# A change to a kernel

A Trainium2 kernel in raw Bass. Each change is traced through the code before it is run; then its result is given, and at the end why.

## The inputs

From the reference program:

~~~python
D_MODEL = 1024
BATCH = 1
SEQ = 512
DEPTH = 1
DEC_BATCH = 8
DEC_SEQ = 1
PAST_LEN = 256
PAGE_SIZE = 128
HEAD_DIM = 64
N_HEADS_A = 8
N_HEADS_B = 8
N_IDX_HEADS = 8
IDX_DIM = 64
TOPK_MAX = 256
D_FF = 4 * D_MODEL
Q_BLOCK = 128
FORGET_BIAS = 2.0
EPS = 1e-6
MASK_VALUE = -1e30
WIDTH_A = N_HEADS_A * HEAD_DIM
WIDTH_B = N_HEADS_B * HEAD_DIM
IN_SIZES = (WIDTH_A, WIDTH_A, WIDTH_A, WIDTH_B, WIDTH_B, WIDTH_B, N_IDX_HEADS * IDX_DIM, IDX_DIM, N_IDX_HEADS, N_HEADS_B, D_MODEL, D_MODEL)
D_IN = 3 * WIDTH_A + 3 * WIDTH_B + N_IDX_HEADS * IDX_DIM + IDX_DIM + N_IDX_HEADS + N_HEADS_B + 2 * D_MODEL
kernel_name = 'hybrid_dsa_fox_decode_step'
~~~

The reference program's inputs, by name, type and shape:

~~~text
x_prompt: float32 [1, 512, 1024]
x_sample: float32 [8, 1, 1024]
cache_k_a: float32 [1, 20, 128, 8, 64]
cache_v_a: float32 [1, 20, 128, 8, 64]
cache_k_idx: float32 [1, 20, 128, 64]
cache_k_b: float32 [1, 20, 128, 8, 64]
cache_v_b: float32 [1, 20, 128, 8, 64]
cache_logf_b: float32 [1, 20, 128, 8]
page_table: int32 [8, 2]
c_prompt: float32 [1, 1024]
c_sample: float32 [8, 1024]
w_ada: float32 [1, 1024, 6144]
b_ada: float32 [1, 6144]
g_norm1: float32 [1, 1024]
w_in: float32 [1, 1024, 5712]
b_forget: float32 [1, 8]
g_qa: float32 [1, 64]
g_ka: float32 [1, 64]
g_qb: float32 [1, 64]
g_kb: float32 [1, 64]
w_o_a: float32 [1, 512, 1024]
w_o_b: float32 [1, 512, 1024]
w_out: float32 [1, 1024, 1024]
g_norm2: float32 [1, 1024]
w_up: float32 [1, 1024, 4096]
w_down: float32 [1, 4096, 1024]
~~~

## The kernel

This version passes the check below. Parts that the changes do not touch are left out, as marked.

~~~python
from contextlib import ExitStack
import numpy as np
import concourse.bass as bass
from concourse import mybir
ALU = mybir.AluOpType
ACT = mybir.ActivationFunctionType
F32 = mybir.dt.float32
F32R = mybir.dt.float32r
I32 = mybir.dt.int32
AX_X = mybir.AxisListType.X
P = 128
DM = 1024
SEQ = 512
# ... lines 14 to 19 left out
NCH = DM // P
QB = SEQ // P
# ... lines 22 to 25 left out
TOPK_P = 128
# ... lines 27 to 45 left out
ADA_BLOCKS = 4
# ... lines 47 to 96 left out
def layer(nc, a):
    ctx = ExitStack()
    with ctx:
        def sem(name):
            return ctx.enter_context(nc.semaphore(name))
# ... lines 102 to 203 left out
        vbuf = [sb(f"vbuf{j}", [P, NPAGE, SEQ], F32, v_at)[0]
                for j, v_at in enumerate((dist_at, dist_at + 4096, at, at + 4096, at + 8192, kv0_at, place["at"], place["at"] + 4096))]
# ... lines 206 to 216 left out
        y_stok, _, at2 = sb("y_stok", [NS, DM], F32, at2)
        assert at2 <= nc.sbuf_usable_end, (at2, nc.sbuf_usable_end)
        ada, _, e1 = sb("ada", [P, ADA_BLOCKS, NCH, SEQ], F32, o_at)
        x_tok, _, e1 = sb("x_tok", [P, QB, DM], F32, e1)
        x_stok, _, e1 = sb("x_stok", [NS, DM], F32, e1)
        cond, _, e1 = sb("cond", [9, DM], F32, e1)
        vec_rows, _, e1 = sb("vec_rows", [64, P], F32, e1)
        sig, _, e1 = sb("sig", [P, NCH * 9], F32, e1)
        cond_t, _, e1 = sb("cond_t", [P, NCH, 32], F32, e1)
        fold, _, e1 = sb("fold", [P, 9], F32, e1)
        nsm0, _, e1 = sb("nsm0", [P, NCH, NS], F32, e1)
        ms0, _, e1 = sb("ms0", [P, 8], F32, e1)
        rs0, _, e1 = sb("rs0", [P, 8], F32, e1)
        assert e1 <= pt_at, (e1, pt_at)
        w_hi3, _, w3_at = sb("w_hi3", [P, NCH, P], F32R, w3_at)
        w_lo3, _, w3_at = sb("w_lo3", [P, NCH, P], F32R, w3_at)
        assert w3_at <= fd_at, (w3_at, fd_at)
        xn = sb("xn", [P, NCH, T], F32, h_lo_at)[0]
        squares = sb("squares", [P, QB + 1, DM], F32, h_hi_at)[0]
        rs_diag = sb("rs_diag", [P, QB + 1, P], F32, h_hi_at)[0]
        rs_all = sb("rs_all", [P, T], F32, h_hi_at + 4 * T * 4)[0]
        mod_row, _, e1 = sb("mod_row", [P, 2, SEQ], F32, ts_at)
        cond_p, _, e2 = sb("cond_p", [P, NCH, 32], F32, ts_at + 2048)
        fold_p, _, e2 = sb("fold_p", [P, 9], F32, e2)
        assert e2 <= e1
        part = [sb(f"part{j}", [P, 2, SEQ], F32, at)[0] for j, at in enumerate((pad_at, padb_at, padb_at + 4096, e1))]
        nrm0, _, e1 = sb("nrm0", [P, 2, SEQ], F32, e1)
        assert e1 <= ts_end
        rs_diag2, _, e1 = sb("rs_diag2", [P, QB + 1, P], F32, base + 25376)
        nacc, _, e1 = sb("nacc", [P, T], F32, e1)
        nrm, _, e1 = sb("nrm", [P, 2, T], F32, e1)
        nsm, _, e1 = sb("nsm", [P, NCH, NS], F32, e1)
        del e1
        zsm, _, e2 = sb("zsm", [P, T], F32, base)
        assert e2 <= base + 4096
        lf, _, e2 = sb("lf", [P, 4, T], F32, fd_at)
        assert e2 <= fd_at + 5 * 4 * SEQ
        bank = [ctx.enter_context(nc.psum_tensor(f"bank{i}", [P, SEQ], F32)) for i in range(8)]
        negf_d = nc.dram_tensor("negf_d", (H, SEQ), F32).ap()
        q_d = nc.dram_tensor("q_d", (2, NS, SEQ), F32).ap()
        wi_d = nc.dram_tensor("wi_d", (NS, H), F32).ap()
        small_landed = sem("small_landed")
        c_landed = sem("c_landed")
        x_landed = [sem("x_landed0"), sem("x_landed1")]
        xs_landed = sem("xs_landed")
        ada_landed = [sem(f"ada_landed{i}") for i in range(ADA_BLOCKS)]
        sq_act = sem("sq_act")
        sq_dve = sem("sq_dve")
        rs0_ready = sem("rs0_ready")
        diag_ready = sem("diag_ready")
        rs_spread = sem("rs_spread")
        rs_all_ready = sem("rs_all_ready")
        xn_dve = sem("xn_dve")
        xs_dve = sem("xs_dve")
        raw_landed = [sem(f"raw_landed{i}") for i in range(RAW)]
        fbc_landed = [sem("fbc_landed0"), sem("fbc_landed1")]
        consts = sem("consts")
        zeroed = sem("zeroed")
        vec_done = sem("vec_done")
        vec_ready = sem("vec_ready")
        cond_ready = sem("cond_ready")
        xt_done = sem("xt_done")
        xt_act = sem("xt_act")
        xt_dve = sem("xt_dve")
        sq_ready = sem("sq_ready")
        sq_used = sem("sq_used")
        ms_ready = sem("ms_ready")
        rs_ready = sem("rs_ready")
        sums_done = sem("sums_done")
        diag2_ready = sem("diag2_ready")
        rs_spread2 = sem("rs_spread2")
        cond_kept = sem("cond_kept")
        part_landed = [sem(f"part_landed{i}") for i in range(4)]
        part_used = sem("part_used")
        mod_done = sem("mod_done")
        mod_row_ready = sem("mod_row_ready")
        mod_turned = sem("mod_turned")
        mod_ready = sem("mod_ready")
        nf_ready = sem("nf_ready")
        scaled_ready = sem("scaled_ready")
        up_hi = sem("up_hi")
        up_lo = sem("up_lo")
        h_hi_ready = sem("h_hi_ready")
        h_lo_ready = sem("h_lo_ready")
        hi_ready = sem("hi_ready")
        lo_ready = sem("lo_ready")
        proj_done = sem("proj_done")
        act_evac = sem("act_evac")
        xs_ready = sem("xs_ready")
        dve_evac = sem("dve_evac")
        tok_done = sem("tok_done")
# ... lines 308 to 389 left out
        ada_v = a["w_ada"][0].rearrange("(k p) n -> p k n", p=P)
# ... lines 391 to 413 left out
        n_pool = a["cache_k_a"].shape[1]
        wup_v = a["w_up"][0].rearrange("(k p) n -> p k n", p=P)
        wdn_v = a["w_down"][0].rearrange("(k p) n -> p k n", p=P)
        sel_at = [0, 0, 256, 640]
        def width(qb):
            return (qb + 1) * P
        ITERATIONS = [(p, s) for p in range(N_PAIRS + 1) for s in range(SLOTS)] + [(N_PAIRS + 1, s) for s in range(5)]
        N_UNITS = N_PAIRS * 2 * QB
        SAMPLE_POWERS = [(5, 7), (6, 1), (8, 2), (8, 4)]
        K_BACK = 6
        def parts(i):
            s = split_slot(i)
            if s == 4:
                return w_hi3[:, :, :], w_lo3[:, :, :]
            if s > 4:
                return kept_hi[:, (s - 5) % N_KEPT], kept_lo[:, (s - 5) % N_KEPT]
            return w_hi[:, s], w_lo[:, s]
        def unit_slope(U):
            m, c = pair_mixer(U // 8)
            return SLOPES[2 * c + U % 2] if m else 1.0
        def half_bank(b, half):
            return bank[b][:, 0:CUT[half + 1] - CUT[half]]
        def os_bank():
            return bank[6][:, 256:256 + 8 * NS].rearrange("p (c m b) -> p m c b", c=4, m=2)
        def out_bank(j):
            return bank[j % 2 + 4 * (j // 2 % 2)]
        def wait_product(engine, n):
            if n in POOL_KEYS:
                engine.wait_ge(prod_pool, POOL_KEYS.index(n) + 1)
            else:
                engine.wait_ge(prod_dve, DVE_KEYS.index(n) + 1)
        def wait_keys(engine, n):
            engine.wait_ge(kv_landed[n % 3], 16 * NPAGE * (n // 3 + 1))
            engine.wait_ge(qbc_landed[n % 2], 16 * (n // 2 + 1))
        block = ctx.enter_context(nc.Block())
        @block.sync
        def _(sp):
            def small(dst, src):
                sp.dma_start(dst, src).then_inc(small_landed, 16)
            x_p = a["x_prompt"][0].rearrange("(t p) n -> p t n", p=P)
            for g in range(2):
# ... lines 455 to 461 stand in the diff
                if i >= RAW:
                    sp.wait_ge(lo_ready, i - RAW + 1)
                for dst, src in tile_dmas(i):
                    sp.dma_start(dst, src).then_inc(raw_landed[i % RAW], 16)
# ... lines 466 to 473 stand in the diff
                small(g_col[64 * half:64 * half + 64, 0:1], a["g_qb"][0].rearrange("(d o) -> d o", o=1))
                small(g_col[64 * half:64 * half + 64, 1:2], a["g_qa"][0].rearrange("(d o) -> d o", o=1))
                small(g_col[64 * half:64 * half + 64, 2:3], a["g_kb"][0].rearrange("(d o) -> d o", o=1))
                small(g_col[64 * half:64 * half + 64, 3:4], a["g_ka"][0].rearrange("(d o) -> d o", o=1))
            small(gk_row[:, 0, :], a["g_kb"][0].partition_broadcast(P))
            small(gk_row[:, 1, :], a["g_ka"][0].partition_broadcast(P))
            small(bforget[ROW_FL:ROW_FL + H, :], a["b_forget"][0].rearrange("(d o) -> d o", o=1))
            small(gq_row[:, 0, :], a["g_qb"][0].partition_broadcast(NS))
            small(gq_row[:, 1, :], a["g_qa"][0].partition_broadcast(NS))
            sp.dma_start(page_row[:, :], a["page_table"].rearrange("(o b) n -> o (b n)", o=1)).then_inc(pages_landed, 16)
            load(3)
            sp.wait_ge(pages_landed, 16)
            pages = [sp.value_load(page_row[0:1, i:i + 1], min_val=0, max_val=n_pool - 1) for i in range(NS * NPAGE)]
            for i in range(RAW, T_PAIR + 2 + RAW - 1):
                load(i)
            def load_part(h):
                if h >= 2:
                    sp.wait_ge(part_used, h - 1)
                n = ADA_BLOCKS + h // 2
                for j in range(2 * h, 2 * h + 2):
                    if j == 3:
                        sp.wait_ge(cond_kept, 1)
                    sp.dma_start(part[j % 4][:, :, :], ada_v[:, 2 * (j % 4):2 * (j % 4) + 2, n * SEQ:(n + 1) * SEQ]).then_inc(part_landed[j % 4], 16)
            load_part(0)
            load_part(1)
            sp.wait_ge(negf_ready, 1)
            sp.dma_start(negf_d, lf[ROW_FL:ROW_FL + H, 1, 0:SEQ]).then_inc(negf_stored, 16)
            sp.wait_ge(smt_ready, 1)
            smt = abias[:, :].rearrange("p (t c) -> p t c", t=QB)
            sp.dma_start(a["k_idx_p"][0, 0].rearrange("(t p) d -> p t d", p=P), smt[:, :, 0:HD]).then_inc(stored, 16)
            sp.dma_start(a["logf_p"][0, 0].rearrange("(t p) d -> p t d", p=P), smt[:, :, ROW_FL:ROW_FL + H]).then_inc(stored, 16)
            sp.dma_start(a["k_idx_s"][0, :, 0, :], sm_tok_s[:, 0:HD]).then_inc(stored, 16)
            sp.dma_start(a["logf_s"][0, :, 0, :], sm_tok_s[:, ROW_FL:ROW_FL + H]).then_inc(stored, 16)
            sp.wait_ge(negf_stored, 16)
            def load_index_page(i):
                for dup in range(2):
                    sp.dma_start(ki_pg[:, i, dup, :], a["cache_k_idx"][0, bass.ds(pages[i], 1)].rearrange("o p d -> p (o d)"))\
                        .then_inc(kip_landed, 16)
                sp.dma_start(lfp[:, i % 2, H * (i // 2):H * (i // 2) + H],
                             a["cache_logf_b"][0, bass.ds(pages[i], 1)].rearrange("o p d -> p (o d)")).then_inc(lfp_landed, 16)
            def query_store(m):
# ... lines 515 to 642 left out
        def _(pool):
# ... lines 644 to 704 left out
            def rest_w(i):
                pool.wait_ge(lo_ready, i)
                pool.wait_ge(hi_ready, i + 1)
                pool.tensor_tensor(parts(i)[1], raw[:, i % RAW], parts(i)[0].bitcast(F32), ALU.subtract).then_inc(lo_ready, 1)
# ... lines 709 to 714 left out
                    .then_inc(prod_pool, 1)
            for p, s in ITERATIONS:
                if s == 0 and 1 <= p <= 5:
                    pool.wait_ge(masks_made, min(2 * p, 9))
                if p:
                    for i in split_at(p, s):
                        rest_w(i)
                if p < N_PAIRS and s in (2, 4):
                    power(2 * p + s // 2 - 1)
                if p == 0 and s in (3, 5, 7):
                    qb = s // 2
                    pool.wait_ge(idx_sum, H * qb)
                    o = sel_at[qb] + qb * P
                    pool.affine_select(out=sel[:, o:o + P], in_=sel[:, o:o + P], compare_op=ALU.is_ge, fill=MASK,
                                       base=0, pattern=[[-1, P]], channel_multiplier=1).then_inc(sel_ready, 1)
                if (p, s) == (5, 5):
                    pool.wait_ge(lg_ready, 8 * 4)
                    pool.iota(dist_s[:, :], pattern=[[1, L]], base=-PAST, channel_multiplier=0, allow_small_or_imprecise_dtypes=True)\
                        .then_inc(s_consts, 1)
                if (p, s) in SAMPLE_POWERS:
                    sample_power(SAMPLE_POWERS.index((p, s)))
                if (p, s) in POOL_KEYS_AT:
                    product(POOL_KEYS[POOL_KEYS_AT.index((p, s))])
            pool.wait_ge(prod_dve, len(DVE_KEYS) - 1)
            pool.wait_ge(pv_done, N_UNITS // 2)
            pool.memset(ptz[:, :, :], 0.0).then_inc(s_consts, 1)
            for half in range(2):
                pool.wait_ge(ms_ready, half + 1)
                pool.tensor_tensor(rs8[:, :], ms8[:, :], neghalf[:, :], ALU.pow).then_inc(rs_ready, 1)
        @block.tensor
        def _(pe):
            mm, tr = nc.tensor.matmul, nc.tensor.transpose
            def warm(n, bk=3):
                for _ in range(n):
                    mm(bank[bk][:, 0:P], ident[:, :], ident[:, :], start=True, stop=True)
            def turn_x(j, ts=range(QB)):
                if ts[0] == 0:
                    if j >= 4:
                        pe.wait_ge([xt_act, xt_dve][j % 2], (j - 4) // 2 + 1)
                for t in ts:
                    last = tr(bank[X_BANK[j]][:, t * P:(t + 1) * P], x_tok[:, t, j * P:(j + 1) * P], ident[:, :])
# ... lines 756 to 770 stand in the diff
                    pe.wait_ge(mod_ready, u)
                for q in range(4):
                    last = mm(bank[7][:, 192 + 36 * u + 9 * q:192 + 36 * u + 9 * q + 9], mod_row[:, u % 2, q * P:(q + 1) * P], fold[:, :],
                              start=True, stop=True)
                last.then_inc(mod_turned, 1)
            pe.wait_ge(consts, 1)
            warm(20)
            pe.wait_ge(x_landed[0], 16)
            for j in range(4):
                turn_x(j, range(2))
            warm(8)
            pe.wait_ge(c_landed, 16 * 5)
            tr(bank[7][:, 0:64], vec_rows[:, :], ident[0:64, 0:64])
            for j in range(NCH):
                last = tr(bank[7][:, 64 + 9 * j:73 + 9 * j], cond[:, j * P:(j + 1) * P], ident[0:9, 0:9])
            last.then_inc(vec_done, 1)
            pe.wait_ge(xs_landed, 16)
            pe.wait_ge(x_landed[1], 16)
            for j in range(4):
                turn_x(j, range(2, QB))
# ... lines 791 to 810 stand in the diff
                if half:
                    last = mm(bank[2][0:NS, col + QB:col + QB + 1], src[:, SEQ:T], ones[:, 0:1], start=True, stop=True)
                return last
            def norm_sums(half):
                pe.wait_ge(sq_used, (NCH - 2) * (half + 1))
                token_sums(half, nacc[:, :], 0)
                pe.wait_ge(sq_ready, NCH * (half + 1))
                token_sums(half, nrm[:, (NCH - 1) % 2, :], 8).then_inc(sums_done, 1)
            def spread_roots(half):
                pe.wait_ge(diag2_ready, half + 1)
                for t in range(2 * half, 2 * half + 2):
                    last = mm(bank[3][:, t * P:(t + 1) * P], ones[:, :], rs_diag2[:, t, :], start=True, stop=True)
                if half:
                    last = mm(bank[6][:, 0:NS], ones[0:NS, :], rs_diag2[0:NS, QB, 0:NS], start=True, stop=True)
                last.then_inc(rs_spread2, 1)
            def half_tile(i, half, out, ks=range(NCH), src=(h_hi, h_lo), k0=0, first=True, last=True):
                cols = slice(CUT[half], CUT[half + 1])
                hi, lo = parts(i)
                for k in ks:
                    x_h, x_l = src[0][:, k0 + k, cols], src[1][:, k0 + k, cols]
                    mm(out, hi[:, k, :], x_h, start=first and k == ks[0], stop=False)
                    mm(out, hi[:, k, :], x_l, start=False, stop=False)
                    end = mm(out, lo[:, k, :], x_h, start=False, stop=last and k == ks[-1])
                return end
            def first_tiles():
                def chunk(tile_, k):
                    pe.wait_ge(h_lo_ready, k + 2)
                    for half in range(2):
# ... lines 839 to 855 stand in the diff
                warm(6)
                for k in range(4, NCH):
                    pe.wait_ge(h_lo_ready, k + 2 + k // 4)
                    for tile_ in range(2):
                        for half in range(2):
                            last = half_tile(tile_, half, half_bank(half + 4 * par(tile_), half), ks=[k], first=False, last=k == NCH - 1)
                            if k == NCH - 1:
                                last.then_inc(proj_done, 1)
            def project(i, half, ks=range(NCH)):
                if ks[0] == 0:
                    if half == 0:
                        pe.wait_ge(hi_ready, i + 1)
                        pe.wait_ge(lo_ready, i + 1)
                    if i >= 1:
                        before = i - 1 if par(i - 1) == par(i) else i - 2
                        pe.wait_ge(act_evac, act_evac_value(before, half))
                end = half_tile(i, half, half_bank(half + 4 * par(i), half), ks, first=ks[0] == 0, last=ks[-1] == NCH - 1)
                if ks[-1] == NCH - 1:
                    end.then_inc(proj_done, 1)
            def mod_part(h):
                p = ADA_AT[h][0]
                if h == 0:
                    pe.wait_ge(smt_ready, 1)
                    pe.wait_ge(cond_kept, 1)
                elif h % 2 == 0:
                    pe.wait_ge(mod_ready, ADA_BLOCKS + h // 2)
                    pe.wait_ge(back_read, 2 * p)
                    before = sum(at[0] < p for at in SIDE)
                    if before:
                        pe.wait_ge(side_read, before)
                for j in range(2 * h, 2 * h + 2):
                    pe.wait_ge(part_landed[j % 4], 16 * (j // 4 + 1))
                    for r in range(2):
                        k = 2 * (j % 4) + r
                        last = mm(bank[3][32 * (k % 4):32 * (k % 4) + 32, :], cond_p[:, k, :], part[j % 4][:, r, :], start=k < 4, stop=k >= 4)
                last.then_inc(part_used, 1)
            def mod_turn_part(n):
                pe.wait_ge(mod_row_ready, ADA_BLOCKS + n + 1)
                for q in range(4):
                    last = mm(bank[3][:, 9 * q:9 * q + 9], mod_row[:, 0, q * P:(q + 1) * P], fold_p[:, :], start=True, stop=True)
                last.then_inc(mod_turned, 1)
            def unit(U):
                return U // 8, U % 2, U % 8 // 2
            def scores(U):
# ... lines 900 to 904 left out
                for hh in range(2):
                    rows = slice(64 * hh, 64 * hh + 64)
# ... lines 907 to 916 left out
            def values(U):
# ... lines 918 to 923 left out
                for kb in range(qb + 1):
                    for hh in range(2):
                        rows = slice(64 * hh, 64 * hh + 64)
# ... lines 927 to 944 left out
            def to_features(p, kd):
# ... lines 946 to 950 left out
                if kd == 0:
                    pe.wait_ge(mod_ready, ADA_BLOCKS + sum(at[0] <= p for at in ADA_AT) // 2)
# ... lines 953 to 955 left out
            def index_scores(n):
# ... lines 957 to 959 left out
                for hh in range(2):
                    rows = slice(64 * hh, 64 * hh + 64)
# ... lines 962 to 1143 left out
            def up_half(b, half, ks=range(NCH)):
                i = T_MLP + b
                end = half_tile(i, half, half_bank(half + 4 * (i % 2), half), ks, first=ks[0] == 0, last=ks[-1] == NCH - 1)
                if ks[-1] == NCH - 1:
# ... lines 1148 to 1212 left out
        def _(act):
# ... lines 1214 to 1237 left out
            def store_x(j):
                act.wait_ge(xt_done, j + 1)
                A(x_t[:, j, 0:SEQ], bank[X_BANK[j]][:, :], ACT.Copy).then_inc(xt_act, 1)
            store_x(0)
            store_x(2)
            def square(half, m):
                act.wait_ge(dve_evac, 2 * NCH + NCH * half + m + 1)
                if m >= 3 or (half, m) == (1, 2):
                    act.wait_ge(sq_used, (NCH - 2) * half + max(m - 2, 0))
                if (half, m) == (1, 1):
                    act.wait_ge(sums_done, 1)
                cols = slice(CUT[half], CUT[half + 1])
                A(nrm[:, m % 2, cols] if m else nacc[:, cols], x_t[:, m, cols], ACT.Square).then_inc(sq_ready, 1)
            act.wait_ge(cond_ready, 1)
            act.wait_ge(rs_spread, 1)
            A(rs_all[:, SEQ:T], bank[7][:, 136:136 + NS], ACT.Copy)
            A(rs_all[:, 0:SEQ], bank[3][:, :], ACT.Copy).then_inc(rs_all_ready, 1)
            def mod_rows(t):
                act.wait_ge(mod_done, t + 1)
                if t >= 2:
                    act.wait_ge(mod_turned, t - 1)
                A(mod_row[:, t % 2, :], bank[2 + t % 2][:, :], ACT.Copy).then_inc(mod_row_ready, 1)
            def round_chunk(src, j, value):
                act.wait_ge(nf_ready, value)
                A(h_hi[:, j, 0:SEQ], src[:, j % 2, 0:SEQ], ACT.Copy).then_inc(h_hi_ready, 1)
            def round_up(half, j):
                act.wait_ge(scaled_ready, (NCH + 1) * half + j + 1)
                cols = slice(SEQ // 2 * half, SEQ // 2 * half + SEQ // 2)
                A(h_hi[:, j, cols], scaled[:, j % 4, :], ACT.Identity, bias=mod_t[:, SHIFT2 + j, 0:1]).then_inc(up_hi, 1)
            def round_up_samples():
                act.wait_ge(scaled_ready, NCH + 1)
                A(h_hi[:, :, SEQ:T], nsm[:, :, :], ACT.Copy).then_inc(up_hi, 1)
            def round_w(i):
                act.wait_ge(raw_landed[i % RAW], landed_value(i))
                if T_MLP <= i < T_MLP + 4:
                    act.wait_ge(proj_done, W_OUT_DONE + NCH + (i - T_MLP) + 1)
                elif T_MLP + 4 <= i < T_MLP + 6:
                    act.wait_ge(proj_done, 2 * T_MLP + i - T_MLP + 1)
                elif i in KEPT:
                    act.wait_ge(proj_done, 2 * T_WO)
                elif i > SPL:
# ... lines 1279 to 1293 stand in the diff
                act.wait_ge(nf_ready, 5 * f + 1)
                A(h_hi[:, cs, SEQ:T], nsm0[:, cs, :], ACT.Copy).then_inc(h_hi_ready, 1)
                for j in range(4 * f, 4 * f + 4):
                    round_chunk(nrm0, j, 5 * f + j % 4 + 2)
            act.wait_ge(xt_done, NCH)
            round_w(2)
            def store_z(p, kd, half):
                m, c = pair_mixer(p)
                i = T_PAIR + 3 * p + kd
                act.wait_ge(proj_done, 2 * i + half + 1)
                if half == 0:
                    if p >= 1:
                        act.wait_ge(tok_done, 3 * (p - 1) + kd + 1)
                    A(z[:, kd, 0:CUT[1]], half_bank(0, 0), ACT.Copy).then_inc(act_evac, 1)
                else:
                    A(z[:, kd, CUT[1]:SEQ], bank[1][:, 0:SEQ - CUT[1]], ACT.Copy)
                    A(z_s[:, 12 * m + 4 * kd + c, :], bank[1][:, SEQ - CUT[1]:HALF], ACT.Copy).then_inc(act_evac, 1)
            def store_gate(j, half):
                i = T_GATE + j
                act.wait_ge(proj_done, 2 * i + half + 1)
                if j < 5:
                    act.wait_ge(k_stored, 16 * N_PAIRS)
                if j >= 9:
                    act.wait_ge(prod_used, 2 * NS)
                if j >= 10:
                    A(gate[:, j, CUT[half]:CUT[half + 1]], half_bank(half + 4 * par(i), half), ACT.Sigmoid).then_inc(act_evac, 1)
                    return
                A(gate[:, j, CUT[half]:CUT[half + 1]], half_bank(half + 4 * par(i), half), ACT.Copy).then_inc(act_evac, 1)
            def exps(U):
                w = width(U % 8 // 2)
                act.wait_ge(lg_ready, U + 1)
                A(lg[:, U % 3, 0:w], lg[:, U % 3, 0:w], ACT.Exp, bias=stat[:, 8 + U % 8:9 + U % 8], scale=unit_slope(U),
                  accum_out=stat[:, 16 + U % 8:17 + U % 8]).then_inc(e_ready, 1)
            def probs(U):
                w = width(U % 8 // 2)
                act.wait_ge(inv_ready, U + 1)
                A(lg[:, U % 3, 0:w], lg[:, U % 3, 0:w], ACT.Copy, scale=stat[:, 26 + U % 2:27 + U % 2]).then_inc(p_ready, 1)
            def store_pt(U):
                hh, qb = U % 2, U % 8 // 2
                act.wait_ge(pt_done, U + 1)
                if U >= 4:
                    act.wait_ge(pv_done, U // 2 - 1)
# ... lines 1336 to 1369 left out
            def mod_rows_part(n):
                act.wait_ge(part_used, 2 * n + 2)
                act.wait_ge(mod_turned, ADA_BLOCKS + n)
# ... lines 1373 to 1385 left out
            for i in range(T_PAIR):
# ... lines 1387 to 1397 left out
                if i:
                    round_w(i + 2)
                if i == 1:
                    act.wait_ge(sm_ready, 1)
                    rows = slice(ROW_FL, ROW_FL + H)
# ... lines 1403 to 1408 left out
            for p, s in ITERATIONS:
# ... lines 1410 to 1413 left out
                for i in split_at(p, s):
                    round_w(i)
# ... lines 1416 to 1454 left out
            for i in range(T_GATE + 5, T_WO):
# ... lines 1456 to 1461 left out
                round_w(i + 2)
# ... lines 1463 to 1470 left out
            for g in range(NCH):
                for half in range(2):
                    if half:
                        round_w(T_WO + g + 2)
# ... lines 1475 to 1478 left out
            for m in range(NCH):
                if m < NCH - 2:
                    round_w(T_WO + NCH + m + 2)
# ... lines 1482 to 1484 left out
            for m in range(NCH):
                if m:
                    square(1, m - 1)
                if m in (1, 2):
                    round_w(T_MLP + m - 1)
                if m in (6, 7):
                    round_w(T_MLP + m - 4)
# ... lines 1492 to 1521 left out
            for b in range(2):
                relu_first(b, 1)
                round_w(T_MLP + b + 4)
# ... lines 1525 to 1564 left out
        def _(dve):
# ... lines 1566 to 1570 left out
            def store_x(j):
                dve.wait_ge(xt_done, j + 1)
                dve.tensor_copy(x_t[:, j, 0:SEQ], bank[X_BANK[j]][:, :]).then_inc(xt_dve, 1)
            def store_xs(f):
                cs = slice(4 * f, 4 * f + 4)
                dve.wait_ge(xt_done, 4 * f + 4)
                dve.tensor_copy(x_t[:, cs, SEQ:T], bank[6][:, 32 * f:32 * f + 32].rearrange("p (j c) -> p j c", c=NS)).then_inc(xs_dve, 1)
            def scale_x(j):
                dve.tensor_tensor(xn[:, j, :], x_t[:, j, :], rs_all[:, :], ALU.mult).then_inc(xn_dve, 1)
# ... lines 1580 to 1584 left out
            store_x(1)
# ... lines 1586 to 1591 left out
            store_x(3)
# ... lines 1593 to 1597 left out
            def norm_mean(half):
                ts = slice(2 * half, 2 * half + 2)
# ... lines 1600 to 1617 left out
            dve.wait_ge(xt_act, 2)
            dve.wait_ge(xt_dve, 2)
            dve.wait_ge(xs_dve, 1)
            for j in range(4):
                scale_x(j)
            def mod_add(t):
                at = slice(4 * ADA_ORDER[t], 4 * ADA_ORDER[t] + 4)
                dve.wait_ge(mod_turned, t + 1)
                dve.tensor_tensor(mod_t[:, at, :], bank[7][:, 192 + 36 * t:228 + 36 * t].rearrange("p (q c) -> p q c", c=9),
                                  vec_t[:, at].unsqueeze(2).to_broadcast([P, 4, 9]), ALU.add).then_inc(mod_ready, 1)
            def mod_add_part(n):
                at = slice(4 * ADA_ORDER[ADA_BLOCKS + n], 4 * ADA_ORDER[ADA_BLOCKS + n] + 4)
                dve.wait_ge(mod_turned, ADA_BLOCKS + n + 1)
# ... lines 1631 to 1636 left out
            def first_half(f):
                cs, hs = slice(4 * f, 4 * f + 4), slice(8 + 4 * f, 12 + 4 * f)
                at = 5 * f
                dve.wait_ge(mod_ready, 2 * f + 2)
                link(dve.scalar_tensor_tensor(out=amul[:, cs, :], in0=mod_t[:, hs, :], scalar=1.0,
                                              in1=vec_t[:, 48 + 4 * f:52 + 4 * f].unsqueeze(2).to_broadcast([P, 4, 9]),
                                              op0=ALU.add, op1=ALU.mult))
                link(dve.tensor_tensor(nsm0[:, cs, :], xn[:, cs, SEQ:T], amul[:, cs, 1:9], ALU.mult))
                dve.tensor_tensor(nsm0[:, cs, :], nsm0[:, cs, :], mod_t[:, cs, 1:9], ALU.add).then_inc(nf_ready, 1)
                for j in range(4 * f, 4 * f + 4):
                    if j >= 2:
                        dve.wait_ge(h_lo_ready, j + (j >= 6))
                    dve.tensor_scalar(nrm0[:, j % 2, :], xn[:, j, 0:SEQ], amul[:, j, 0:1], mod_t[:, j, 0:1],
                                      ALU.mult, ALU.add).then_inc(nf_ready, 1)
                    if j % 4 == 0:
                        dve.wait_ge(nf_ready, at + 1)
                        dve.wait_ge(h_hi_ready, at + 1)
                        dve.tensor_tensor(h_lo[:, cs, SEQ:T], nsm0[:, cs, :], h_hi[:, cs, SEQ:T].bitcast(F32),
                                          ALU.subtract).then_inc(h_lo_ready, 1)
                    else:
                        rest_h(nrm0, j - 1, at + j % 4 + 1)
                rest_h(nrm0, 4 * f + 3, at + 5)
            def scale_rows():
                link(dve.tensor_scalar(amul[:, :, :], mod_t[:, SCALE2:SCALE2 + NCH, :], 1.0, None, ALU.add))
                link(dve.tensor_tensor(amul[:, :, :], amul[:, :, :],
                                       vec_t[:, 56:64].unsqueeze(2).to_broadcast([P, NCH, 9]), ALU.mult))
            def up_samples():
                dve.wait_ge(rs_spread2, 2)
                link(dve.tensor_tensor(nsm[:, :, :], x_t[:, :, SEQ:T], bank[6][:, 0:NS].unsqueeze(1).to_broadcast([P, NCH, NS]), ALU.mult))
                link(dve.tensor_tensor(nsm[:, :, :], nsm[:, :, :], amul[:, :, 1:9], ALU.mult))
                dve.tensor_tensor(nsm[:, :, :], nsm[:, :, :], mod_t[:, SHIFT2:SHIFT2 + NCH, 1:9], ALU.add).then_inc(scaled_ready, 1)
            def rest_up_samples():
                dve.wait_ge(scaled_ready, NCH + 1)
                dve.wait_ge(up_hi, NCH + 1)
                dve.tensor_tensor(h_lo[:, :, SEQ:T], nsm[:, :, :], h_hi[:, :, SEQ:T].bitcast(F32), ALU.subtract).then_inc(up_lo, 1)
            def scale_up(half, j):
                cols = slice(SEQ // 2 * half, SEQ // 2 * half + SEQ // 2)
                if j == 0:
                    dve.wait_ge(rs_spread2, half + 1)
                if j >= 4:
                    dve.wait_ge(up_lo, (NCH + 1) * half + j - 3)
                dve.scalar_tensor_tensor(out=scaled[:, j % 4, :], in0=x_t[:, j, cols], scalar=amul[:, j, 0:1], in1=bank[3][:, cols],
                                         op0=ALU.mult, op1=ALU.mult).then_inc(scaled_ready, 1)
            def rest_up(half, j):
                cols = slice(SEQ // 2 * half, SEQ // 2 * half + SEQ // 2)
                dve.wait_ge(scaled_ready, (NCH + 1) * half + j + 1)
                dve.wait_ge(up_hi, (NCH + 1) * half + j + 1)
                dve.scalar_tensor_tensor(out=h_lo[:, j, cols], in0=scaled[:, j % 4, :], scalar=mod_t[:, SHIFT2 + j, 0:1],
                                         in1=h_hi[:, j, cols].bitcast(F32), op0=ALU.add, op1=ALU.subtract).then_inc(up_lo, 1)
            def rest_w(i):
# ... lines 1687 to 1704 stand in the diff
            dve.wait_ge(xn_dve, NCH)
            first_half(1)
            rest_w(2)
            dve.wait_ge(small_landed, 16 * N_SMALL)
            dve.wait_ge(gq_consts, 1)
            dve.scalar_tensor_tensor(out=gq[:, 0:1], in0=gq_scale[:, 0:1], scalar=g_col[:, 2:3], in1=g_col[:, 0:1],
                                     op0=ALU.mult, op1=ALU.mult)
            dve.scalar_tensor_tensor(out=gq[:, 1:5], in0=gq_scale[:, 1:5], scalar=g_col[:, 3:4], in1=g_col[:, 1:2].to_broadcast([P, 4]),
                                     op0=ALU.mult, op1=ALU.mult)
            def index_sum(n):
                qb, h = 1 + n // H, n % H
                w = width(qb)
                dve.wait_ge(idx_relu, n + 1)
                out = sel[:, sel_at[qb]:sel_at[qb] + w]
                if h == 0:
                    ins = dve.tensor_scalar(out, rbuf[:, n % 2, 0:w], wi_tok[:, qb, h:h + 1], 0.0, ALU.mult, ALU.add)
                else:
                    dve.wait_ge(idx_sum, n)
                    ins = dve.scalar_tensor_tensor(out=out, in0=rbuf[:, n % 2, 0:w], scalar=wi_tok[:, qb, h:h + 1],
                                                   in1=out, op0=ALU.mult, op1=ALU.add)
                ins.then_inc(idx_sum, 1)
            def top_round(r):
                rounds = TOPK_P // 8
                blocks = (1, 3) if r < rounds else (2,)
                views = [(sel[:, sel_at[qb]:sel_at[qb] + width(qb)], top8) for qb, top8 in zip(blocks, (m8, m8b))]
                dve.wait_ge(sel_ready, 3)
                done = steps[0]
                for blk, top8 in views:
                    dve.max(out=top8[:, :], in_=blk).then_inc(dve_self, 1)
                for n, (blk, top8) in enumerate(views):
                    dve.wait_ge(dve_self, done + n + 1)
                    dve.match_replace(out=blk, in_to_replace=top8[:, :], in_values=blk, imm_value=TAKEN).then_inc(dve_self, 1)
                steps[0] += 2 * len(views)
                dve.wait_ge(dve_self, steps[0])
                if r % rounds == rounds - 1:
                    for (blk, _), qb in zip(views, blocks):
                        w = width(qb)
                        link(dve.tensor_scalar(blk, blk, TAKEN, 1.0, ALU.is_equal, ALU.subtract))
                        last = dve.scalar_tensor_tensor(out=blk, in0=blk, scalar=-MASK, in1=dist[:, SEQ - w:SEQ],
                                                        op0=ALU.mult, op1=ALU.add)
                        if r == 2 * rounds - 1:
# ... lines 1746 to 1836 left out
            def top_s(rounds, last):
                for _ in range(rounds):
# ... lines 1839 to 1864 left out
            rows = slice(ROW_FL, ROW_FL + H)
# ... lines 1866 to 1871 left out
            rest_w(3)
# ... lines 1873 to 1879 left out
            rest_w(4)
# ... lines 1881 to 1884 left out
            rest_w(5)
            rest_w(6)
            for p, s in ITERATIONS:
# ... lines 1888 to 1890 left out
                if p == 0:
                    for i in split_at(p, s):
                        rest_w(i)
# ... lines 1894 to 1962 left out
            for i in range(T_GATE + 5, T_WO):
# ... lines 1964 to 1984 left out
                rest_w(i + 2)
            for g in range(NCH):
# ... lines 1987 to 1989 left out
                for half in range(2):
                    cols = slice(CUT[half], CUT[half + 1])
# ... lines 1992 to 2000 left out
                rest_w(T_WO + g + 2)
# ... lines 2002 to 2016 left out
            def sum_square(half, m):
                cols = slice(CUT[half], CUT[half + 1])
# ... lines 2019 to 2022 left out
            def add_out(half, m):
                j = NCH * half + m
                dve.wait_ge(proj_done, W_OUT_DONE + j + 1)
                add_gated(out_bank(j), half, slice(m, m + 1), slice(16 + m, 17 + m), m, 2 * NCH + j)
            for m in range(NCH):
                if m < NCH - 2:
                    rest_w(T_WO + NCH + m + 2)
# ... lines 2030 to 2032 left out
            for m in range(NCH):
                if m == 1:
                    rest_w(T_MLP)
                    norm_diag(0)
                if m == 2:
                    rest_w(T_MLP + 1)
# ... lines 2039 to 2046 left out
                if m == 7:
                    rest_w(T_MLP + 2)
# ... lines 2049 to 2051 left out
            rest_w(T_MLP + 3)
# ... lines 2053 to 2056 left out
            def rest_first(b, half):
                cols = slice(CUT[half], CUT[half + 1])
# ... lines 2059 to 2089 left out
            for b in range(2):
                square_first(b, 1)
                rest_w(T_MLP + b + 4)
# ... lines 2093 to 2099 left out
            for q in range(2):
                with dve.Fori(0 if q else 1, 4) as it:
                    for b in range(4):
# ... lines 2103 to 2108 left out
                        for half in range(2):
                            slot = 2 * (b % 2) + half
                            cols = slice(CUT[half], CUT[half + 1])
# ... lines 2112 to 2154 left out
~~~

## The check

Each version is built for the chip and then run in the instruction-level simulator with its race detector on. The run must end, and the outputs must be finite and agree with the reference within bounds. A version can fail by a data race, a semaphore race, a deadlock, NaN or inf, wrong values, a read of memory that it has not written, or a refusal by the build. The simulator fills memory that was never written with NaN and refuses most reads of bytes that still belong to an earlier tile.

## Change 1, to the kernel above

~~~diff
--- before.py
+++ after.py
@@ -455,7 +455,8 @@
                 sp.dma_start(x_tok[:, 2 * g:2 * g + 2, :], x_p[:, 2 * g:2 * g + 2, :]).then_inc(x_landed[g], 16)
             def load_ada(t):
                 b = ADA_ORDER[t]
-                sp.dma_start(ada[:, t], ada_v[:, :, b * SEQ:(b + 1) * SEQ]).then_inc(ada_landed[t], 16)
+                for ks in [slice(0, 4), slice(4, NCH)] if t == 3 else [slice(0, NCH)]:
+                    sp.dma_start(ada[:, t, ks], ada_v[:, ks, b * SEQ:(b + 1) * SEQ]).then_inc(ada_landed[t], 16)
             def load(i):
                 if i == T_SMALL:
                     sp.wait_ge(zeroed, 1)
@@ -466,8 +467,8 @@
             load_ada(0)
             load_ada(1)
             load(0)
+            load_ada(2)
             load(1)
-            load_ada(2)
             load_ada(3)
             load(2)
             for half in range(2):
@@ -756,15 +757,16 @@
                 if ts[-1] == QB - 1:
                     last = tr(bank[6][:, 8 * j:8 * j + 8], x_stok[:, j * P:(j + 1) * P], ident[0:NS, 0:NS])
                     last.then_inc(xt_done, 1)
-            def mod_product(t):
-                if t >= 2:
+            def mod_product(t, rounds=(0, 1)):
+                if t >= 2 and rounds[0] == 0:
                     pe.wait_ge(mod_row_ready, t - 1)
-                pe.wait_ge(ada_landed[t], 16)
-                for r in range(2):
+                for r in rounds:
+                    pe.wait_ge(ada_landed[t], 16 * (r + 1) if t == 3 else 16)
                     for j in range(4):
                         last = mm(bank[2 + t % 2][32 * j:32 * j + 32, :], cond_t[:, 4 * r + j, :], ada[:, t, 4 * r + j, :],
                                   start=r == 0, stop=r == 1)
-                last.then_inc(mod_done, 1)
+                if rounds[-1] == 1:
+                    last.then_inc(mod_done, 1)
             def mod_turn(u):
                 pe.wait_ge(mod_row_ready, u + 1)
                 if u:
@@ -791,20 +793,20 @@
             warm(8)
             pe.wait_ge(cond_ready, 1)
             mod_product(0)
-            warm(8)
             pe.wait_ge(diag_ready, 1)
             for t in range(QB):
                 mm(bank[3][:, t * P:(t + 1) * P], ones[:, :], rs_diag[:, t, :], start=True, stop=True)
             mm(bank[7][:, 136:136 + NS], ones[0:NS, :], rs_diag[0:NS, QB, 0:NS], start=True, stop=True).then_inc(rs_spread, 1)
+            turn_x(4)
+            turn_x(5)
             pe.wait_ge(rs_all_ready, 1)
             mod_turn(0)
-            mod_product(1)
-            turn_x(4)
-            turn_x(5)
-            mod_turn(1)
             turn_x(6)
             turn_x(7)
-            warm(8)
+            mod_product(1)
+            warm(6, 2)
+            mod_turn(1)
+            warm(20)
             def token_sums(half, src, col):
                 for t in range(2 * half, 2 * half + 2):
                     last = mm(bank[2][:, col + t:col + t + 1], src[:, t * P:(t + 1) * P], ones[:, 0:1], start=True, stop=True)
@@ -839,17 +841,21 @@
                         half_tile(tile_, half, half_bank(half + 4 * par(tile_), half), ks=[k], first=k == 0, last=False)
                 pe.wait_ge(hi_ready, 1)
                 pe.wait_ge(lo_ready, 1)
-                for k in range(4):
-                    chunk(0, k)
-                    warm(2)
+                pe.wait_ge(xt_act, 4)
+                pe.wait_ge(xt_dve, 4)
+                chunk(0, 0)
+                warm(2)
+                chunk(0, 1)
                 mod_product(2)
-                mod_product(3)
+                chunk(0, 2)
+                chunk(0, 3)
+                mod_turn(2)
+                mod_product(3, (0,))
                 pe.wait_ge(hi_ready, 2)
                 pe.wait_ge(lo_ready, 2)
-                pe.wait_ge(xt_dve, 4)
                 chunk(1, 0)
+                mod_product(3, (1,))
                 chunk(1, 1)
-                mod_turn(2)
                 mod_turn(3)
                 chunk(1, 2)
                 chunk(1, 3)
@@ -1279,15 +1285,15 @@
                     act.wait_ge(proj_done, 2 * (i - SPL + 1))
                 A(parts(i)[0], raw[:, i % RAW], ACT.Copy).then_inc(hi_ready, 1)
             mod_rows(0)
+            store_x(4)
+            store_x(6)
             act.wait_ge(raw_landed[0], landed_value(0))
             link(A(raw[:, 0, :, ROW_FL:ROW_FL + H], raw[:, 0, :, FL - KI:GA - KI], ACT.Copy))
             round_w(0)
             mod_rows(1)
-            store_x(4)
-            store_x(6)
-            round_w(1)
             for f in range(2):
                 if f == 1:
+                    round_w(1)
                     mod_rows(2)
                     mod_rows(3)
                 cs = slice(4 * f, 4 * f + 4)
@@ -1687,18 +1693,19 @@
                 dve.wait_ge(hi_ready, i + 1)
                 dve.tensor_tensor(parts(i)[1], raw[:, i % RAW], parts(i)[0].bitcast(F32), ALU.subtract).then_inc(lo_ready, 1)
             mod_add(0)
-            rest_w(0)
             store_x(5)
-            mod_add(1)
-            dve.wait_ge(xn_dve, 4)
-            first_half(0)
-            rest_w(1)
             store_x(7)
             store_xs(1)
+            rest_w(0)
             dve.wait_ge(xt_act, 4)
             dve.wait_ge(xt_dve, 4)
             dve.wait_ge(xs_dve, 2)
-            for j in range(4, NCH):
+            scale_x(4)
+            mod_add(1)
+            dve.wait_ge(xn_dve, 5)
+            first_half(0)
+            rest_w(1)
+            for j in range(5, NCH):
                 scale_x(j)
             mod_add(2)
             mod_add(3)
~~~

### Trace

1. Hunks in diff order:
- SP `load_ada`: block 3 becomes two DMAs (k 0..3, k 4..7), each adding 16 to `ada_landed[3]`.
- SP order: `load_ada(2)` now precedes `load(1)`.
- PE `mod_product` gains `rounds`; for t == 3 round r waits `ada_landed[3] >= 16*(r+1)`. Banks 2 and 3; `mod_done` comes after round 1 only.
- PE prologue: turns of x 4..7 move ahead of `mod_product(1)`; `warm(6, 2)` touches bank 2 and `warm(20)` bank 3.
- PE `first_tiles`: new waits on `xt_act` and `xt_dve`; products 2 and 3 and turn 2 are interleaved with chunks.
- ACT: `store_x(4)`, `store_x(6)` move ahead of `round_w(0)`; `round_w(1)` moves to f == 1.
- DVE: `store_x(5)`, `store_x(7)`, `store_xs(1)` go before `rest_w(0)`; `scale_x(4)` goes before `first_half(0)`, with the `xn_dve` wait raised to 5.

2. Do the split DMAs cover block 3? Slices 0..3 and 4..7 of `ada[:, 3]` take the matching slices of `ada_v`. Round 0 reads `4*0+j` = 0..3 and round 1 reads 4..7. Coverage and shapes agree, and the full total is 32.

3. Can `ada_landed[3] >= 16` be met with the first half still missing? SP issues DMA A (k 0..3) and DMA B (k 4..7) back to back in the `for ks` loop, with no wait between them. Both use `.then_inc(ada_landed[t], 16)` with t = 3. The Trainium skill's page "DMA: Bandwidth & Descriptors" says that a DMA's 16 arrives as per-engine increments of one, that two DMAs in flight on one semaphore can together fill a lower threshold, and that completion is not FIFO per issuing engine. For example, A has 12 increments and B has 4: the semaphore reads 16 while four engines' shares of A are absent. PE then passes the round 0 wait and reads `ada[:, 3, 0..3]`.

4. Does another wait close that? Before `mod_product(3, (0,))`, PE waits `mod_row_ready >= 2`, which comes from ACT's rows 0 and 1 and rests on `ada_landed[0]` and `[1]`. `mod_turn(2)` adds `mod_row_ready >= 3`, resting on `ada_landed[2]`. `lo_ready >= 1` rests on `raw_landed[0]`. Each concerns another semaphore and another DMA. SP issues `load(2)` after B, but PE reaches round 0 before its `hi_ready >= 2`, and that concerns tile 1, not tile 2. Nothing orders B's increments after A's completion or after PE's wait for 16. The intermediate wait stays ambiguous: a semaphore race, with unordered reads of `ada` behind it.

5. Do the other DMA semaphores show this shape? `x_landed` is one semaphore per half, `c_landed` is awaited at its full `16 * 5`, and `small_landed` at `16 * N_SMALL`. `part_landed[j % 4]` is reused at higher thresholds, but for h >= 2 SP waits `part_used >= h - 1` before reissuing into a slot: for j = 4, h = 2, `part_used >= 1` means PE has already passed `part_landed[0] >= 16`. `ada_landed[3]` has no such gate. Round 1's wait for 32 is the total and is sound.

6. PSUM accumulation across the split: block 3 uses bank 3, with start in round 0 and stop in round 1. Between them stands `chunk(1, 0)`, whose half banks are `half + 4*par`, so 0/1 or 4/5. No `warm` falls between. The group survives.

7. `warm(6, 2)` overwrites bank 2. Its last reader, ACT `mod_rows(0)`, is finished, because `mod_turn(0)` waited `mod_row_ready >= 1`. `warm(20)` on bank 3 follows `mod_turn(1)`, which waited `mod_row_ready >= 2`, so `mod_rows(1)` has read. `mod_product(1)` on bank 3 stays behind `rs_all_ready`.

8. Does the earlier `turn_x(4)` collide with the DVE read of bank 6 (`store_xs(0)`)? The call sits in unprinted lines. PE's earlier waits `diag_ready` and `cond_ready` remain ahead of it. The crossed waits `rs_all_ready` and `mod_row_ready` come from ACT, whose printed waits there are `cond_ready`, `rs_spread` and `mod_done`, which carry no later DVE work. No printed ordering with DVE was lost. The `X_BANK` values are not printed; the turns keep waits on the store four chunks earlier.

9. Could tile 0 now overwrite an x bank? `first_tiles` waits `xt_act >= 4` and `xt_dve >= 4` before `chunk(0, 0)`, covering chunks 0..7.

10. Deadlock walk. PE posts `xt_done` 5 and 6, then turn 0, then 7 and 8. `turn_x(6)` needs `xt_act >= 2` and `turn_x(7)` needs `xt_dve >= 2`, both from initial stores. ACT: rows 0, stores 4 and 6, `round_w(0)`, rows 1. DVE: add 0, stores 5 and 7, xs 1, `rest_w(0)` on `hi_ready >= 1`, scale 4, add 1 on `mod_turned >= 2`. PE's `mod_turn(1)` needs `mod_row_ready >= 2` and `mod_ready >= 1`, both reachable. The first half then yields `h_lo_ready` 5. `chunk(0, 0..3)` needs 2..5.
- `mod_turn(2)` needs rows 2, which ACT makes after `round_w(1)` with `mod_done >= 3`, given by product 2 ahead of it on PE.
- `lo_ready >= 2` comes from `rest_w(1)`.
- `mod_turn(3)` needs `mod_row_ready >= 4`, after product 3 round 1, and `mod_ready >= 3`, from `mod_add(2)`. No cycle appears.

11. Aliases: `xn` lies at `h_lo_at`, and `rs_all` at chunk 4 of `h_hi`. `first_half(0)` writes `h_lo` and `h_hi` chunks 0..3 only, so chunk 4 of `xn` survives, and `rs_all` survives for `scale_x(5..7)`. `dve.wait_ge(xn_dve, NCH)` precedes `first_half(1)`, so `rs_all` is free when ACT writes `h_hi` chunk 4. `xn_dve >= 5` matches four plus one scales.

12. Weighing: rotation, banks, aliases and counts hold as far as printed. The one fault is the intermediate threshold of 16 on `ada_landed[3]`, with two unordered DMAs adding to it. The structure exists on every schedule, though stale data need not appear. Forecast: the race detector should report a semaphore race at that wait. The remaining doubt is whether it treats two DMAs of one queue as ordered.

Verdict before the run: it fails with a semaphore race (chance of passing: 12 in 100).

### Result

The version failed with a semaphore race.

~~~text
SemaphoreRace: PE (I-1762) waits for semaphore $108 ada_landed3 >= 16, which can be met by SP (I-184) (incremented it to 16) and also by SP (I-185) (incremented it to 32): on hardware the wait may pass after either.
~~~

## Trying a fix

Step 3 found this fault: I-184 and I-185 are the two block 3 transfers that SP issues in `load_ada(3)`, and PE's I-1762 is round 0's wait for 16 on `ada_landed3`. A repair needs a separate semaphore for the second half.

~~~diff
--- before.py
+++ after.py
@@ -260,5 +260,5 @@
         x_landed = [sem("x_landed0"), sem("x_landed1")]
         xs_landed = sem("xs_landed")
-        ada_landed = [sem(f"ada_landed{i}") for i in range(ADA_BLOCKS)]
+        ada_landed = [sem(f"ada_landed{i}") for i in range(ADA_BLOCKS + 1)]
         sq_act = sem("sq_act")
         sq_dve = sem("sq_dve")
@@ -457,5 +457,5 @@
                 b = ADA_ORDER[t]
                 for ks in [slice(0, 4), slice(4, NCH)] if t == 3 else [slice(0, NCH)]:
-                    sp.dma_start(ada[:, t, ks], ada_v[:, ks, b * SEQ:(b + 1) * SEQ]).then_inc(ada_landed[t], 16)
+                    sp.dma_start(ada[:, t, ks], ada_v[:, ks, b * SEQ:(b + 1) * SEQ]).then_inc(ada_landed[t + ks.start // 4], 16)
             def load(i):
                 if i == T_SMALL:
@@ -762,5 +762,5 @@
                     pe.wait_ge(mod_row_ready, t - 1)
                 for r in rounds:
-                    pe.wait_ge(ada_landed[t], 16 * (r + 1) if t == 3 else 16)
+                    pe.wait_ge(ada_landed[t + r if t == 3 else t], 16)
                     for j in range(4):
                         last = mm(bank[2 + t % 2][32 * j:32 * j + 32, :], cond_t[:, 4 * r + j, :], ada[:, t, 4 * r + j, :],
~~~

Each half of block 3 now has its own semaphore and each round waits for that half's full 16, so no other transfer can meet either wait. Blocks 0 to 2 keep index `t`, and index 4 is the added entry. The risks are one more semaphore, a left-out use of `ada_landed`, and a second fault among the moved turns and stores that the first one hid. The order walk finds none, so a pass is likely. Chance of passing: 86 in 100.

The patched version passed the check.

The pass confirms that the patch cures the fault, in the simulator only, as the patched version was not run on a chip. It adds no order beyond each half's own full count and keeps the split and every move, giving up one more semaphore. "A repair needs a separate semaphore for the second half" is too strong: a round 0 wait for 32 also closes the race, but gives up round 0's early start. No hunk was tested alone.

## Why change 1 failed

The deciding rule is in the message and in the Trainium skill's page "DMA: Bandwidth & Descriptors": a DMA's 16 is a sum of per-engine increments, so a wait below the total of two DMAs in flight on one semaphore proves neither complete. Before the change each block had one DMA, and 16 was its whole count. By that page a chip would be exposed too: PE could multiply `ada[:, 3, 0..3]` before all of it landed.

The trace in hindsight. The forecast was right. Steps 3 and 4 decided it.

One statement in step 8 is false for the later turns: "No printed ordering with DVE was lost". `turn_x(6)` and `turn_x(7)` formerly followed `mod_turn(1)`, whose `pe.wait_ge(mod_ready, u)` waits for 1 from DVE's `mod_add(0)`; they now precede it. It holds for `turn_x(4)`, the case the step asks about.

Two smaller statements are false as well. Step 1 calls the `xt_dve` wait in `first_tiles` new, but `pe.wait_ge(xt_dve, 4)` already stood before `chunk(1, 0)` and only moved up; the `xt_act` wait is new. Step 11 says that `first_half(0)` writes `h_hi`, but the printed writes of `h_hi` chunks 0..3 are ACT's, in its loop for `f == 0`. Neither changes the verdict.

Step 8 also rests on unprinted lines, the `store_xs(0)` call and `X_BANK`. The patched version keeps the reordering, so its pass settles that doubt and the deadlock walk of step 10 in the simulator only. The closing doubt of step 12 is settled by the message: the two DMAs of one queue are not treated as ordered.

To carry over. When one DMA is split into pieces that keep a shared semaphore, check every wait below the new total: unless the increments that such a wait does not count are ordered after the wait or after the increments it counts, give the piece awaited early its own semaphore or wait for the total.
